# Adaptively normalised block with gated convolution and bidirectional recurrent branches, float32

A Trainium2 kernel in Tile, and a series of changes to it. Each change is traced through the code, then its result is given.

A start section computes the modulation vectors from `wada`, normalises `xcat` into `xr_` and splits it into the float32r pairs `xh` and `xl`, while six early projections accumulate in `acc0`. After that `slot` runs 154 weight blocks in the order of `block_order`: each block is two `raw` loads, two splits into `whi` and `wlo`, and 48 matmuls into one PSUM bank, with loads three blocks and splits two blocks ahead. VectorE and ScalarE work of the recurrence, the convolution and the layer norm waits in the queue `side`, from which `run_side` takes items after each half of a slot according to a cost budget. `gt_step` computes `gth` one round per slot, and the last loop applies it, adds the input and forms the final norm. Tile derives the semaphores from the tile accesses, and the slots of each tag limit how far one engine may run ahead of another.

## The inputs

The reference program's inputs, by name, type and shape:

~~~text
x: float32 [1, 256, 2048]
c: float32 [1, 2048]
ctx: float32 [1, 256, 2048]
c_ctx: float32 [2048]
w_ada: float32 [1, 2048, 6144]
b_ada: float32 [1, 6144]
norm_g: float32 [1, 2048]
w_in: float32 [1, 2048, 14336]
b_in: float32 [1, 14336]
conv_dw: float32 [1, 31, 2048]
conv_dw_b: float32 [1, 2048]
conv_ln_g: float32 [1, 2048]
conv_ln_b: float32 [1, 2048]
w_conv_out: float32 [1, 2048, 2048]
rnn_conv: float32 [1, 2, 4, 2048]
rnn_conv_b: float32 [1, 2, 2048]
rnn_w_r: float32 [1, 2, 16, 128, 128]
rnn_b_r: float32 [1, 2, 2048]
rnn_w_i: float32 [1, 2, 16, 128, 128]
rnn_b_i: float32 [1, 2, 2048]
rnn_lam: float32 [1, 2, 2048]
w_rnn_out: float32 [1, 2048, 2048]
w_o: float32 [1, 2048, 2048]
final_g: float32 [2048]
~~~

## The kernel

This version passes the check below.

~~~python
from collections import deque
from contextlib import ExitStack
import concourse.bass as bass
import concourse.tile as tile
from concourse import mybir
from concourse._compat import with_exitstack
F32 = mybir.dt.float32
F32R = mybir.dt.float32r
AF = mybir.ActivationFunctionType
ALU = mybir.AluOpType
PSUM = bass.MemoryType.PSUM
ADD, MUL, SUB = ALU.add, ALU.mult, ALU.subtract
P = 128
KT = 16
T = 256
GW = 64
CW = 31
NEARLY = 6
XRB = 5
EPS = 1e-6
BUD_XR, BUD_ZR, BUD, BUD_LN = 10.5, 3.0, 3.0, 2.6
BA, BG, BZC, BXR, BZR, BGC, BGR = 0, 16, 32, 48, 64, 80, 96
_PCOLS = {}
_n = 0
for _name, _w in (("b_in", 112), ("b_ada", 96), ("norm_g", 32), ("dw", KT * CW), ("dwb", KT), ("lng", KT),
                  ("lnb", KT), ("rconv", 2 * 4 * KT), ("rcb", 2 * KT), ("br", 2 * KT), ("bi", 2 * KT),
                  ("lam", 2 * KT), ("fg", KT), ("sel", 2), ("cc", 2 * KT)):
    _PCOLS[_name] = (_n, _w)
    _n += _w
NPAR = _n
def block_order():
    seq = [("in", BXR + m) for m in range(NEARLY, KT)]
    seq += [("in", BZR + m) for m in range(KT)]
    seq += [("in", BGR + m) for m in range(KT)]
    for m in range(KT):
        seq += [("in", BA + m), ("in", BG + m)]
    seq += [("rnn", m) for m in range(KT)]
    seq += [("in", BZC + m) for m in range(KT)]
    seq += [("in", BGC + m) for m in range(KT)]
    seq += [("conv", m) for m in range(KT)]
    seq += [("o", m) for m in range(KT)]
    return seq
@with_exitstack
def block_kernel(ctx, tc, xcat, par, wada, wearly, wall, wgate, out):
    nc = tc.nc
    V, A, PE, SP = nc.vector, nc.scalar, nc.tensor, nc.sync
    const = ctx.enter_context(tc.tile_pool(name="const", bufs=1))
    wraw_p = ctx.enter_context(tc.tile_pool(name="wraw", bufs=4))
    whl_p = ctx.enter_context(tc.tile_pool(name="whl", bufs=4))
    ps = ctx.enter_context(tc.tile_pool(name="ps", bufs=6, space=PSUM))
    ps1 = ctx.enter_context(tc.tile_pool(name="ps1", bufs=1, space=PSUM))
    def psum(name):
        return ps.tile([P, 512], F32, tag="b", name=name)
    pt = const.tile([P, NPAR], F32, name="pt")
    SP.dma_start(out=pt, in_=par)
    def pc(name, i, n=1):
        a, w = _PCOLS[name]
        return pt[:, a + i:a + i + n]
    def pall(name):
        a, w = _PCOLS[name]
        return pt[:, a:a + w]
    ones = const.tile([P, P], F32, name="ones")
    V.memset(ones, 1.0 / 2048.0)
    epst = const.tile([P, 1], F32, name="epst")
    V.memset(epst, EPS)
    csil = const.tile([P, KT, 32], F32, name="csil")
    V.memset(csil, 0.0)
    A.activation(out=csil[:, :, 0:2], in_=pall("cc").rearrange("p (k v) -> p k v", v=2), func=AF.Silu)
    sh2 = const.tile([P, KT, 2], F32, name="sh2")
    sc2 = const.tile([P, KT, 2], F32, name="sc2")
    gth = const.tile([P, KT, 2], F32, name="gth")
    hbin = const.tile([P, 112], F32, name="hbin")
    V.tensor_scalar(out=hbin, in0=pall("b_in"), scalar1=0.5, scalar2=None, op0=MUL)
    hdw = pall("dw")
    V.tensor_scalar(out=hdw, in0=hdw, scalar1=0.5, scalar2=None, op0=MUL)
    hbr = const.tile([P, 2 * KT], F32, name="hbr")
    V.tensor_scalar(out=hbr, in0=pall("br"), scalar1=0.5, scalar2=None, op0=MUL)
    hbi = const.tile([P, 2 * KT], F32, name="hbi")
    V.tensor_scalar(out=hbi, in0=pall("bi"), scalar1=0.5, scalar2=None, op0=MUL)
    m4sp = const.tile([P, 2 * KT], F32, name="m4sp")
    p2sp = const.tile([P, 2 * KT], F32, name="p2sp")
    sp_a = const.tile([P, 2 * KT], F32, name="sp_a")
    sp_b = const.tile([P, 2 * KT], F32, name="sp_b")
    sp_c = const.tile([P, 2 * KT], F32, name="sp_c")
    lam = pall("lam")
    A.activation(out=sp_a, in_=lam, func=AF.Abs)
    A.activation(out=sp_a, in_=sp_a, func=AF.Exp, scale=-1.0)
    V.tensor_scalar(out=sp_b, in0=sp_a, scalar1=2.0, scalar2=None, op0=ADD)
    V.reciprocal(out=sp_b, in_=sp_b)
    V.tensor_tensor(out=sp_a, in0=sp_a, in1=sp_b, op=MUL)
    V.tensor_tensor(out=sp_b, in0=sp_a, in1=sp_a, op=MUL)
    V.tensor_scalar(out=sp_c, in0=sp_b, scalar1=1.0 / 17, scalar2=1.0 / 15, op0=MUL, op1=ADD)
    for d in (13, 11, 9, 7, 5, 3, 1):
        V.tensor_tensor(out=sp_c, in0=sp_c, in1=sp_b, op=MUL)
        V.tensor_scalar(out=sp_c, in0=sp_c, scalar1=1.0 / d, scalar2=None, op0=ADD)
    V.tensor_tensor(out=sp_c, in0=sp_c, in1=sp_a, op=MUL)
    V.tensor_scalar(out=sp_a, in0=lam, scalar1=-1.0, scalar2=0.0, op0=MUL, op1=ALU.max)
    V.scalar_tensor_tensor(out=sp_c, in0=sp_c, scalar=2.0, in1=sp_a, op0=MUL, op1=ADD)
    V.tensor_scalar(out=m4sp, in0=sp_c, scalar1=-4.0, scalar2=None, op0=MUL)
    V.tensor_scalar(out=p2sp, in0=sp_c, scalar1=2.0, scalar2=None, op0=MUL)
    xh = const.tile([P, KT, 2, T], F32R, name="xh")
    xl = const.tile([P, KT, 2, T], F32R, name="xl")
    hp = const.tile([P, 2 * KT, T], F32, name="hp")
    hbuf, p2 = hp[:, :KT, :], hp[:, KT:, :]
    xr_ = hp.rearrange("p (k s) t -> p k (s t)", s=2)
    def split(hi, lo, src):
        A.activation(out=hi, in_=src, func=AF.Copy)
        V.tensor_tensor(out=lo, in0=src, in1=hi.bitcast(F32), op=SUB)
    def load(src):
        raw = wraw_p.tile([P, 1024], F32, tag="raw", name="raw")
        SP.dma_start(out=raw, in_=src)
        return raw
    def wsplit(raw):
        hi = whl_p.tile([P, 1024], F32R, tag="whi", name="whi")
        lo = whl_p.tile([P, 1024], F32R, tag="wlo", name="wlo")
        split(hi, lo, raw)
        return hi, lo
    def rsqrt(dst, tmp, src):
        A.activation(out=dst, in_=src, func=AF.Sqrt, bias=epst)
        V.reciprocal(out=dst, in_=dst)
        V.tensor_tensor(out=tmp, in0=dst, in1=dst, op=MUL)
        V.scalar_tensor_tensor(out=tmp, in0=src, scalar=EPS, in1=tmp, op0=ADD, op1=MUL)
        V.tensor_scalar(out=tmp, in0=tmp, scalar1=-0.5, scalar2=1.5, op0=MUL, op1=ADD)
        V.tensor_tensor(out=dst, in0=dst, in1=tmp, op=MUL)
    def ada_mms(acc, raw, rnd):
        for i in range(2):
            k = 2 * rnd + i
            q = k % 4
            PE.matmul(out=acc[32 * q:32 * q + 32, :], lhsT=csil[:, k, :], rhs=raw[:, 512 * i:512 * i + 512],
                      start=(k < 4), stop=(k >= 12), tile_position=(0, 32 * q))
    def ada_fin(acc, row_p, g):
        row = row_p.tile([P, 512], F32, tag="row", name="row", bufs=1)
        V.tensor_copy(row, acc)
        tp = ps1.tile([P, 4, 2], F32, tag="tp", name="tp")
        for i in range(4):
            PE.matmul(out=tp[:, i, :], lhsT=row[:, 128 * i:128 * i + 128], rhs=pall("sel"), start=True, stop=True)
        j, grp = g % 4, g // 4
        dst = (sh2, sc2, gth)[grp][:, 4 * j:4 * j + 4, :]
        V.tensor_tensor(out=dst, in0=tp, in1=pc("b_ada", 8 * g, 8).rearrange("p (k v) -> p k v", v=2), op=ADD)
        if grp == 1:
            V.scalar_tensor_tensor(out=dst, in0=dst, scalar=1.0,
                                   in1=pc("norm_g", 8 * j, 8).rearrange("p (k v) -> p k v", v=2),
                                   op0=ADD, op1=MUL)
        if grp == 2:
            V.tensor_scalar(out=dst, in0=dst, scalar1=0.5, scalar2=None, op0=MUL)
    def mm3(acc, first, last, triples):
        n = len(triples)
        for i, (w, x) in enumerate(triples):
            PE.matmul(out=acc, lhsT=w, rhs=x, start=(first and i == 0), stop=(last and i == n - 1))
    acc0 = [psum(f"xr{m}") for m in range(NEARLY)]
    with ExitStack() as st:
        sp = st.enter_context(tc.tile_pool(name="start", bufs=1))
        ada_p = st.enter_context(tc.tile_pool(name="ada", bufs=8))
        row_p = st.enter_context(tc.tile_pool(name="row", bufs=2))
        for i in range(4):
            SP.dma_start(out=xr_[:, 4 * i:4 * i + 4, :], in_=xcat[:, 4 * i:4 * i + 4, :])
        ms = ps1.tile([P, 512], F32, tag="tp", name="ms")
        for k in range(KT):
            sq = row_p.tile([P, 512], F32, tag="sq", name="sq")
            A.activation(out=sq, in_=xr_[:, k, :], func=AF.Square)
            PE.matmul(out=ms, lhsT=ones, rhs=sq, start=(k == 0), stop=(k == KT - 1))
        rinv = sp.tile([P, 512], F32, name="rinv")
        rtmp = sp.tile([P, 512], F32, name="rtmp")
        rms = sp.tile([P, 512], F32, name="rms")
        V.tensor_copy(rms, ms)
        rsqrt(rinv, rtmp, rms)
        def early(j, wt):
            for k in range(4 * j, 4 * j + 4):
                xk = xr_[:, k, :]
                V.tensor_tensor(out=xk, in0=xk, in1=rinv, op=MUL)
                for s in range(2):
                    V.tensor_scalar(out=xk[:, T * s:T * s + T], in0=xk[:, T * s:T * s + T],
                                    scalar1=sc2[:, k, 1 - s:2 - s], scalar2=sh2[:, k, 1 - s:2 - s],
                                    op0=MUL, op1=ADD)
                split(xh[:, k].rearrange("p s t -> p (s t)"), xl[:, k].rearrange("p s t -> p (s t)"), xk)
            w2 = [wsplit(w) for w in wt]
            def products(m):
                hi, lo = w2[m // 2]
                tr3 = []
                for kk in range(4):
                    c = 512 * (m % 2) + 128 * kk
                    k = 4 * j + kk
                    tr3 += [(hi[:, c:c + 128], xh[:, k]), (hi[:, c:c + 128], xl[:, k])]
                for kk in range(4):
                    c = 512 * (m % 2) + 128 * kk
                    tr3 += [(lo[:, c:c + 128], xh[:, 4 * j + kk])]
                mm3(acc0[m].rearrange("p (s t) -> p s t", s=2), j == 0, j == 3, tr3)
            return [lambda m=m: products(m) for m in range(NEARLY)]
        todo = []
        for j in range(4):
            for i, g in enumerate((4 + j, j)):
                acc = ps1.tile([P, 512], F32, tag="ada", name="ada")
                for rnd in range(8):
                    raw = ada_p.tile([P, 1024], F32, tag="ada", name="adaraw")
                    SP.dma_start(out=raw, in_=wada[g, rnd])
                    ada_mms(acc, raw, rnd)
                    if rnd % 3 == 1 and todo:
                        todo.pop(0)()
                ada_fin(acc, row_p, g)
            for f in todo:
                f()
            todo = early(j, [load(wearly[j, i]) for i in range(NEARLY // 2)])
        s = 0
        for f in todo:
            f()
    seq = block_order()
    NS = len(seq)
    raws, parts = {}, {}
    def stage_load(s):
        if s < NS:
            raws[s] = [load(wall[s, h]) for h in range(2)]
    def stage_split(s, h):
        if s < NS:
            parts[s, h] = wsplit(raws[s][h])
    def block_mms(s, acc, movh, movl, half):
        hi, lo = parts.pop((s, half))
        tr3 = []
        for kk in range(8):
            k = 8 * half + kk
            w = hi[:, 128 * kk:128 * kk + 128]
            tr3 += [(w, movh(k)), (w, movl(k))]
        for kk in range(8):
            tr3 += [(lo[:, 128 * kk:128 * kk + 128], movh(8 * half + kk))]
        mm3(acc, half == 0, half == 1, tr3)
    both = (lambda k: xh[:, k], lambda k: xl[:, k])
    lat = (lambda k: xh[:, k, 1, :], lambda k: xl[:, k, 1, :])
    ctxp = (lambda k: xh[:, k, 0, :], lambda k: xl[:, k, 0, :])
    side = deque()
    carry = [0.0]
    def run_side(budget):
        carry[0] += budget
        while side and carry[0] > 0:
            cost, f = side.popleft()
            f()
            carry[0] -= cost
        if not side:
            carry[0] = min(carry[0], 0.0)
    ph1 = ExitStack()
    rp = ph1.enter_context(tc.tile_pool(name="rnn", bufs=2))
    XR, GW_, HU = {}, {}, {}
    emitted = [-1]
    have_h, have_z = set(), set()
    def seg(t, d):
        v = t.rearrange("p (s t) -> p s t", s=2)
        return v if d == 0 else v[:, ::-1, :]
    def tap(d, j, m):
        return pc("rconv", (d * 4 + j) * KT + m)
    def r_evac(m, acc):
        while emitted[0] < 2 * (m - XRB) + 2:
            run_side(0.5)
        xr = XR[m] = rp.tile([P, 2, T], F32, tag="xr", name="xr", bufs=XRB)
        A.activation(out=xr, in_=acc.rearrange("p (s t) -> p s t", s=2), func=AF.Identity,
                     bias=pc("b_in", BXR + m))
        for h in (2 * m, 2 * m + 1):
            r_tick(h)
        if m == KT - 1:
            for h in range(2 * KT, 2 * KT + 5):
                r_tick(h)
    def r_first(h):
        m, d = h // 2, h % 2
        xc = rp.tile([P, 512], F32, tag="xc", name="xc", bufs=5)
        HU[h] = {"xc": xc}
        A.activation(out=seg(xc, d), in_=XR[m], func=AF.Identity, scale=tap(d, 0 if d else 3, m),
                     bias=pc("rcb", d * KT + m))
        if d == 0:
            gw = GW_[m] = rp.tile([P, 512], F32, tag="gw", name="gw", bufs=1)
            SP.dma_start(out=gw, in_=wgate[m])
    def r_tap(h, j):
        m, d = h // 2, h % 2
        xr, xc = XR[m], seg(HU[h]["xc"], d)
        if d == 0:
            o, i, w = xc[:, :, j:], xr[:, :, :T - j], tap(0, 3 - j, m)
        else:
            o, i, w = xc[:, :, :T - j], xr[:, :, j:], tap(1, j, m)
        V.scalar_tensor_tensor(out=o, in0=i, scalar=w, in1=o, op0=MUL, op1=ADD)
    def r_split_hi(h):
        m, d = h // 2, h % 2
        u = HU[h]
        u["ch"] = rp.tile([P, 512], F32R, tag="ch", name="ch", bufs=2)
        u["cl"] = rp.tile([P, 512], F32R, tag="cl", name="cl", bufs=2)
        A.activation(out=u["ch"], in_=u["xc"], func=AF.Copy)
    def r_split_g(m):
        gh = rp.tile([P, 512], F32R, tag="gh", name="gh", bufs=1)
        gl = rp.tile([P, 512], F32R, tag="gl", name="gl", bufs=1)
        split(gh, gl, GW_[m])
        GW_[m] = (gh, gl)
    def r_split_lo(h):
        u = HU[h]
        V.tensor_tensor(out=u["cl"], in0=u["xc"], in1=u["ch"].bitcast(F32), op=SUB)
    def r_gates(h):
        m, d = h // 2, h % 2
        u = HU[h]
        gh, gl = GW_[m]
        ch, cl = u["ch"], u["cl"]
        u["tr"] = rp.tile([P, 512], F32, tag="tr", name="tr", bufs=4)
        u["ti"] = rp.tile([P, 512], F32, tag="ti", name="ti", bufs=3)
        u["a"] = rp.tile([P, 512], F32, tag="a", name="a", bufs=2)
        i = h % 2 * KT + m
        for q, dst, hb in ((0, u["tr"], hbr), (1, u["ti"], hbi)):
            acc = psum("gate")
            c = 128 * (2 * d + q)
            mm3(acc, True, True, [(gh[:, c:c + 128], ch), (gh[:, c:c + 128], cl), (gl[:, c:c + 128], ch)])
            A.activation(out=dst, in_=acc, func=AF.Tanh, scale=0.5, bias=hb[:, i:i + 1])
        A.activation(out=u["a"], in_=u["tr"], func=AF.Exp, scale=m4sp[:, i:i + 1], bias=m4sp[:, i:i + 1])
        A.activation(out=u["tr"], in_=u["tr"], func=AF.Tanh, scale=p2sp[:, i:i + 1], bias=p2sp[:, i:i + 1])
        if d == 1:
            for g in (h - 1, h):
                A.activation(out=HU[g]["tr"], in_=HU[g]["tr"], func=AF.Sqrt)
    def r_mul(h, i):
        u = HU[h]
        if i == 0:
            V.scalar_tensor_tensor(out=u["tr"], in0=u["a"], scalar=1.0, in1=u["tr"], op0=ADD, op1=MUL)
        elif i == 1:
            V.scalar_tensor_tensor(out=u["ti"], in0=u["ti"], scalar=1.0, in1=u["xc"], op0=ADD, op1=MUL)
        else:
            V.tensor_tensor(out=u["ti"], in0=u["ti"], in1=u["tr"], op=MUL)
    def r_scan(h):
        u = HU[h]
        r = (lambda t: t) if h % 2 == 0 else (lambda t: t[:, ::-1])
        V.tensor_tensor_scan(out=r(u["tr"]), data0=r(u["a"]), data1=r(u["ti"]), initial=0.0, op0=MUL, op1=ADD)
    def r_sum(h):
        m = h // 2
        f, b = HU.pop(h - 1)["tr"], HU.pop(h)["tr"]
        del XR[m], GW_[m]
        have_h.add(m)
        if m not in have_z:
            V.tensor_tensor(out=hbuf[:, m], in0=f[:, T:], in1=b[:, :T], op=ADD)
        else:
            hs = rp.tile([P, T], F32, tag="hs", name="hs", bufs=1)
            V.tensor_tensor(out=hs, in0=f[:, T:], in1=b[:, :T], op=ADD)
            hz_product(m, hs)
    def hz_product(m, other):
        V.scalar_tensor_tensor(out=other, in0=other, scalar=0.25, in1=hbuf[:, m], op0=MUL, op1=MUL)
        split(xh[:, m, 0, :], xl[:, m, 0, :], other)
    def r_tick(t):
        s5, s3, s2, s1 = (x if 0 <= x < 2 * KT else None for x in (t - 5, t - 3, t - 2, t - 1))
        def add(x, cost, f, *args):
            if x is not None:
                side.append((cost, lambda: f(x, *args)))
        add(s2, 0.0, r_split_hi)
        add(s5, 0.66, r_mul, 0)
        add(s1, 0.66, r_tap, 1)
        add(s5, 0.66, r_mul, 1)
        add(s1, 0.66, r_tap, 2)
        add(s5, 0.6, r_mul, 2)
        add(s1, 0.66, r_tap, 3)
        add(s5, 0.6, r_scan)
        add(s2, 0.6, r_split_lo)
        if s5 is not None and s5 % 2:
            add(s5, 1.2, r_sum)
        add(s3, 0.0, r_gates)
        if s2 is not None and s2 % 2 == 0:
            side.append((0.6, lambda: r_split_g(s2 // 2)))
        if t < 2 * KT:
            side.append((0.0, lambda: r_first(t)))
        side.append((0.0, lambda: emitted.__setitem__(0, t)))
    def evac_zr(m, acc):
        tz = rp.tile([P, T], F32, tag="tz", name="tz", bufs=2)
        zz = hbuf[:, m] if m not in have_h else rp.tile([P, T], F32, tag="hs", name="zz", bufs=1)
        A.activation(out=tz, in_=acc, func=AF.Tanh, scale=0.5, bias=hbin[:, BZR + m:BZR + m + 1])
        A.activation(out=zz, in_=acc, func=AF.Identity, bias=pc("b_in", BZR + m))
        V.scalar_tensor_tensor(out=zz, in0=tz, scalar=1.0, in1=zz, op0=ADD, op1=MUL)
        have_z.add(m)
        if m in have_h:
            hz_product(m, zz)
    gt = {"n": None}
    def gt_step():
        n = gt["n"]
        if n is None or n >= 32:
            return
        if n % 8 == 0:
            gt["acc"] = ps1.tile([P, 512], F32, tag="ada", name="ada")
        raw = tp2.tile([P, 1024], F32, tag="gtraw", name="gtraw")
        SP.dma_start(out=raw, in_=wada[8 + n // 8, n % 8])
        ada_mms(gt["acc"], raw, n % 8)
        if n % 8 == 7:
            ada_fin(gt["acc"], tp2, 8 + n // 8)
        gt["n"] = n + 1
    def slot(s, mov, N, budget):
        acc = psum(f"acc{s}")
        view = acc[:, :N] if N == T else acc.rearrange("p (s t) -> p s t", s=2)
        stage_load(s + 3)
        for h in range(2):
            block_mms(s, view, *mov, h)
            stage_split(s + 2, h)
            run_side(budget / 2)
        gt_step()
        return acc if N == 512 else acc[:, :N]
    s = 0
    for i in range(2):
        stage_load(i)
        for h in range(2):
            stage_split(i, h)
    stage_load(2)
    for m in range(NEARLY):
        r_evac(m, acc0[m])
    for m in range(NEARLY, KT):
        r_evac(m, slot(s, both, 512, BUD_XR))
        s += 1
    for m in range(KT):
        evac_zr(m, slot(s, lat, T, BUD_ZR))
        s += 1
    for m in range(KT):
        acc = slot(s, lat, T, BUD)
        A.activation(out=p2[:, m], in_=acc, func=AF.Tanh, scale=0.5, bias=hbin[:, BGR + m:BGR + m + 1])
        s += 1
    run_side(1e9)
    ph1.close()
    ph2 = ExitStack()
    cp = ph2.enter_context(tc.tile_pool(name="conv", bufs=1))
    tp2 = ph2.enter_context(tc.tile_pool(name="ctmp", bufs=2))
    vb = hbuf
    cv = cp.tile([P, KT, T], F32, name="cv")
    zc = cp.tile([P, KT, T], F32, name="zc")
    tgc = vb
    av = {}
    def conv_ops(ms):
        ops = []
        def first(m):
            A.activation(out=cv[:, m], in_=vb[:, m], func=AF.Identity,
                         scale=hdw[:, m * CW + 15:m * CW + 16], bias=pc("dwb", m))
        def tapop(m, j):
            d = j - 15
            n = GW - abs(d)
            o0, i0 = max(0, -d), max(0, d)
            o = cv[:, m].rearrange("p (r c) -> p r c", c=GW)[:, :, o0:o0 + n]
            i = vb[:, m].rearrange("p (r c) -> p r c", c=GW)[:, :, i0:i0 + n]
            V.scalar_tensor_tensor(out=o, in0=i, scalar=hdw[:, m * CW + j:m * CW + j + 1], in1=o, op0=MUL, op1=ADD)
        for m in ms:
            ops.append((0.0, lambda m=m: first(m)))
        for j in range(CW):
            if j != 15:
                for m in ms:
                    ops.append((0.37, lambda m=m, j=j: tapop(m, j)))
        return ops
    def evac_a(m, acc):
        av[m] = tp2.tile([P, T], F32, tag="av", name="av")
        A.activation(out=av[m], in_=acc, func=AF.Identity, bias=pc("b_in", BA + m))
    def evac_g(m, acc):
        tg = tp2.tile([P, T], F32, tag="tg", name="tg")
        A.activation(out=tg, in_=acc, func=AF.Tanh, scale=0.5, bias=hbin[:, BG + m:BG + m + 1])
        V.scalar_tensor_tensor(out=vb[:, m], in0=tg, scalar=1.0, in1=av.pop(m), op0=ADD, op1=MUL)
    gt["n"] = 0
    for m in range(KT):
        evac_a(m, slot(s, lat, T, BUD))
        s += 1
        evac_g(m, slot(s, lat, T, BUD))
        if m % 2:
            side.extend(conv_ops((m - 1, m)))
        s += 1
    for m in range(KT):
        acc = slot(s, ctxp, T, BUD)
        V.scalar_tensor_tensor(out=p2[:, m], in0=p2[:, m], scalar=1.0, in1=acc, op0=ADD, op1=MUL)
        s += 1
    for m in range(KT):
        acc = slot(s, lat, T, BUD)
        A.activation(out=zc[:, m], in_=acc, func=AF.Silu, bias=pc("b_in", BZC + m))
        s += 1
    run_side(1e9)
    rstd = tp2.tile([P, T], F32, tag="rstd", name="rstd", bufs=1)
    mean = tp2.tile([P, T], F32, tag="mean", name="mean", bufs=1)
    var = tp2.tile([P, T], F32, tag="var", name="var", bufs=1)
    mps = ps1.tile([P, T], F32, tag="tp", name="mps")
    for m in range(KT):
        PE.matmul(out=mps, lhsT=ones, rhs=cv[:, m], start=(m == 0), stop=(m == KT - 1))
    V.tensor_copy(mean, mps)
    vps = ps1.tile([P, T], F32, tag="tp", name="vps")
    lsq = {}
    def ln_center(m):
        V.tensor_tensor(out=cv[:, m], in0=cv[:, m], in1=mean, op=SUB)
        sq = tp2.tile([P, T], F32, tag="sq", name="sq", bufs=3)
        A.activation(out=sq, in_=cv[:, m], func=AF.Square)
        lsq[m] = sq
        ln_var(m - 2)
    def ln_var(m):
        if m >= 0:
            PE.matmul(out=vps, lhsT=ones, rhs=lsq.pop(m), start=(m == 0), stop=(m == KT - 1))
    def ln_rstd():
        ln_var(KT - 2)
        ln_var(KT - 1)
        V.tensor_copy(var, vps)
        rsqrt(rstd, mean, var)
    def ln_a(m):
        V.tensor_tensor(out=cv[:, m], in0=cv[:, m], in1=rstd, op=MUL)
        A.activation(out=cv[:, m], in_=cv[:, m], func=AF.Silu, scale=pc("lng", m), bias=pc("lnb", m))
    def ln_b(m):
        V.tensor_tensor(out=cv[:, m], in0=cv[:, m], in1=zc[:, m], op=MUL)
        split(xh[:, m, 0, :], xl[:, m, 0, :], cv[:, m])
    for m in range(KT):
        side.append((0.4, lambda m=m: ln_center(m)))
    side.append((5.0, ln_rstd))
    for m in range(KT + 1):
        if m < KT:
            side.append((0.4, lambda m=m: ln_a(m)))
        if m:
            side.append((0.8, lambda m=m: ln_b(m - 1)))
    for m in range(KT):
        acc = slot(s, lat, T, BUD_LN)
        A.activation(out=tgc[:, m], in_=acc, func=AF.Tanh, scale=0.5, bias=hbin[:, BGC + m:BGC + m + 1])
        s += 1
    run_side(1e9)
    for m in range(KT):
        acc = slot(s, ctxp, T, 0.0)
        V.scalar_tensor_tensor(out=tgc[:, m], in0=tgc[:, m], scalar=1.0, in1=acc, op0=ADD, op1=MUL)
        V.tensor_tensor(out=p2[:, m], in0=p2[:, m], in1=tgc[:, m], op=ADD)
        split(xh[:, m, 1, :], xl[:, m, 1, :], p2[:, m])
        s += 1
    fps = ps1.tile([P, T], F32, tag="tp", name="fps")
    for m in range(KT):
        xt = tp2.tile([P, T], F32, tag="xt", name="xt")
        SP.dma_start(out=xt, in_=xcat[:, m, T:])
        acc = slot(s, lat, T, 0.0)
        V.scalar_tensor_tensor(out=vb[:, m], in0=acc, scalar=gth[:, m, 0:1], in1=xt, op0=MUL, op1=ADD)
        sq = tp2.tile([P, T], F32, tag="sq", name="sq", bufs=3)
        A.activation(out=sq, in_=vb[:, m], func=AF.Square)
        if m:
            PE.matmul(out=fps, lhsT=ones, rhs=sqp, start=(m == 1), stop=False)
        sqp = sq
        A.activation(out=vb[:, m], in_=vb[:, m], func=AF.Copy, scale=pc("fg", m))
        s += 1
    PE.matmul(out=fps, lhsT=ones, rhs=sqp, start=False, stop=True)
    V.tensor_copy(var, fps)
    rsqrt(rstd, mean, var)
    for i in range(4):
        o = vb[:, 4 * i:4 * i + 4]
        V.tensor_tensor(out=o, in0=o, in1=rstd.unsqueeze(1).to_broadcast([P, 4, T]), op=MUL)
        SP.dma_start(out=out[:, 4 * i:4 * i + 4, :], in_=o)
    ph2.close()
def _pack(i):
    import numpy as np
    def cols(a):
        a = np.asarray(a)
        return np.moveaxis(a.reshape(a.shape[:-1] + (-1, P)), -1, 0)
    sel = np.zeros((P, 2), np.float32)
    for q in range(4):
        for v in range(2):
            sel[32 * q + v, v] = 1.0
    two = lambda a: np.repeat(cols(a)[:, :, None], 2, axis=2)
    cc = np.stack([cols(i["c"][0]), cols(i["c_ctx"])], axis=2)
    parts = {
        "b_in": cols(i["b_in"][0]), "b_ada": two(i["b_ada"][0]), "norm_g": two(i["norm_g"][0]),
        "dw": np.moveaxis(cols(i["conv_dw"][0]), 1, 2), "dwb": cols(i["conv_dw_b"][0]),
        "lng": cols(i["conv_ln_g"][0]), "lnb": cols(i["conv_ln_b"][0]),
        "rconv": cols(i["rnn_conv"][0]), "rcb": cols(i["rnn_conv_b"][0]), "br": cols(i["rnn_b_r"][0]),
        "bi": cols(i["rnn_b_i"][0]), "lam": cols(i["rnn_lam"][0]), "fg": cols(i["final_g"]),
        "sel": sel, "cc": cc,
    }
    par = np.concatenate([parts[n].reshape(P, -1) for n in _PCOLS], axis=1)
    xcat = np.concatenate([cols(i["ctx"][0]).transpose(0, 2, 1), cols(i["x"][0]).transpose(0, 2, 1)], axis=2)
    wada = i["w_ada"][0].reshape(8, 2, P, 12, 512).transpose(3, 0, 2, 1, 4).reshape(12, 8, P, 1024)
    def tiles(w):
        return w.reshape(KT, P, -1, P).transpose(2, 1, 0, 3)
    mats = {"in": tiles(i["w_in"][0]), "conv": tiles(i["w_conv_out"][0]), "rnn": tiles(i["w_rnn_out"][0]),
            "o": tiles(i["w_o"][0])}
    wall = np.stack([mats[a][m].reshape(P, 2, 1024).transpose(1, 0, 2) for a, m in block_order()])
    e = mats["in"][BXR:BXR + NEARLY].reshape(NEARLY // 2, 2, P, 4, 4 * P)
    wearly = e.transpose(3, 0, 2, 1, 4).reshape(4, NEARLY // 2, P, 1024)
    g = np.stack([i["rnn_w_r"][0], i["rnn_w_i"][0]], axis=1)
    wgate = g.transpose(2, 3, 0, 1, 4).reshape(KT, P, 512)
    return {"xcat": xcat, "par": par, "wada": wada, "wearly": wearly, "wall": wall, "wgate": wgate}
def kernel(**inputs):
    import numpy as _np
    import concourse.bacc as _bacc
    import concourse.tile as _tile
    from concourse import mybir as _mybir
    from concourse.bass_utils import run_bass_kernel_spmd as _run
    nc = _bacc.Bacc("TRN2", target_bir_lowering=False, num_devices=1)
    arrays, args = {}, []
    for name, a in _pack({k: _np.asarray(v) for k, v in inputs.items()}).items():
        a = _np.ascontiguousarray(a)
        arrays[f"in_{name}_dram"] = a
        args.append(nc.dram_tensor(f"in_{name}_dram", a.shape, _mybir.dt.from_np(a.dtype), kind="ExternalInput").ap())
    args.append(nc.dram_tensor("out_0_dram", (P, KT, T), _mybir.dt.float32, kind="ExternalOutput").ap())
    with _tile.TileContext(nc) as tc:
        with tc.manual_schedule():
            block_kernel(tc, *args)
    r = _run(nc, [arrays], core_ids=[0])
    o = r.results[0]["out_0_dram"]
    return _np.ascontiguousarray(o.transpose(2, 1, 0).reshape(1, T, KT * P))
~~~

## The check

Each version is built for the chip and then run in the instruction-level simulator with its race detector on. The run must end, and the outputs must be finite and agree with the reference within bounds. A version can fail by a data race (a PSUM bank conflict among them), a semaphore race, a deadlock, NaN or inf, wrong values, a read of memory that it has not written, or a refusal by the build. The simulator fills memory that was never written with NaN and refuses most reads of bytes that still belong to an earlier tile. Tile gives a tile its slot at its first write; tiles of one tag take their slots in the order in which the code first writes them, while other ready work may be reordered; a deadlock over slots is found when the kernel is built.

## Change 1, to the kernel above

~~~diff
--- before.py
+++ after.py
@@ -499,11 +499,18 @@
         A.activation(out=tgc[:, m], in_=acc, func=AF.Tanh, scale=0.5, bias=hbin[:, BGC + m:BGC + m + 1])
         s += 1
     run_side(1e9)
+    def gt_chunk(g):
+        acc = ps1.tile([P, 512], F32, tag="ada", name="ada")
+        for rnd in range(8):
+            ada_mms(acc, load(wada[g, rnd]), rnd)
+        ada_fin(acc, tp2, g)
     for m in range(KT):
         acc = slot(s, ctxp, T, 0.0)
         V.scalar_tensor_tensor(out=tgc[:, m], in0=tgc[:, m], scalar=1.0, in1=acc, op0=ADD, op1=MUL)
         V.tensor_tensor(out=p2[:, m], in0=p2[:, m], in1=tgc[:, m], op=ADD)
         split(xh[:, m, 1, :], xl[:, m, 1, :], p2[:, m])
+        if m % 4 == 1:
+            gt_chunk(8 + m // 4)
         s += 1
     fps = ps1.tile([P, T], F32, tag="tp", name="fps")
     for m in range(KT):
@@ -511,14 +518,11 @@
         SP.dma_start(out=xt, in_=xcat[:, m, T:])
         acc = slot(s, lat, T, 0.0)
         V.scalar_tensor_tensor(out=vb[:, m], in0=acc, scalar=gth[:, m, 0:1], in1=xt, op0=MUL, op1=ADD)
-        sq = tp2.tile([P, T], F32, tag="sq", name="sq", bufs=3)
+        sq = tp2.tile([P, T], F32, tag="sq", name="sq")
         A.activation(out=sq, in_=vb[:, m], func=AF.Square)
-        if m:
-            PE.matmul(out=fps, lhsT=ones, rhs=sqp, start=(m == 1), stop=False)
-        sqp = sq
+        PE.matmul(out=fps, lhsT=ones, rhs=sq, start=(m == 0), stop=(m == KT - 1))
         A.activation(out=vb[:, m], in_=vb[:, m], func=AF.Copy, scale=pc("fg", m))
         s += 1
-    PE.matmul(out=fps, lhsT=ones, rhs=sqp, start=False, stop=True)
     V.tensor_copy(var, fps)
     rsqrt(rstd, mean, var)
     for i in range(4):
~~~

This adds `gt_chunk`, which computes `gth` inside the conv-output loop while the existing `gt_step` calls remain, and accumulates `fps` directly from a `sq` tile requested with the pool's default `bufs`. Two things are to be checked: whether the `raw` slots suffice for the loads of `gt_chunk` beside those `stage_load` holds, and whether tag `sq` may be requested with different `bufs` in `ln_center` and the last loop.

Each `slot(s, ctxp, T, 0.0)` issues `stage_load(s + 3)` and splits both halves of block s+2. On return tag `raw` holds block s+3's two tiles, and two of its four slots are free. The eight loads of a `gt_chunk` pass through those two: each tile is read by the two matmuls of `ada_mms` that follow its load. `gt_step` takes nothing here, because its `n` reached 32 in the 32 slots of the `evac_a`/`evac_g` loop. The `raw` slots suffice.

Both requests for `sq` go to `tp2`, opened with `bufs=2`. `ln_center` asks sixteen times with `bufs=3`, and the `run_side(1e9)` ahead of `gt_chunk` empties `side`, so all sixteen requests precede the last loop. That loop asks `tp2.tile([P, T], F32, tag="sq", name="sq")`, which means two. Tiles of one tag in a pool share one set of slots, and a set has one count. Three is already fixed, so the first trip of the last loop makes a request that contradicts it, and the kernel cannot be built.

Verdict: the build refuses it.

Result: the version was refused by the build.

~~~text
AssertionError: In a pool, same tags must have the same bufs, align_bytes and offset, but bufs 2 != 3 or align_bytes 32 != 32 or offset None != None for sq
  line 580, in kernel: block_kernel(tc, *args)
  line 521, in block_kernel: sq = tp2.tile([P, T], F32, tag="sq", name="sq")
~~~

## Change 2, to the kernel above

~~~diff
--- before.py
+++ after.py
@@ -129,7 +129,7 @@
             PE.matmul(out=acc[32 * q:32 * q + 32, :], lhsT=csil[:, k, :], rhs=raw[:, 512 * i:512 * i + 512],
                       start=(k < 4), stop=(k >= 12), tile_position=(0, 32 * q))
     def ada_fin(acc, row_p, g):
-        row = row_p.tile([P, 512], F32, tag="row", name="row", bufs=1)
+        row = row_p.tile([P, 512], F32, tag="row", name="row")
         V.tensor_copy(row, acc)
         tp = ps1.tile([P, 4, 2], F32, tag="tp", name="tp")
         for i in range(4):
@@ -370,9 +370,7 @@
             return
         if n % 8 == 0:
             gt["acc"] = ps1.tile([P, 512], F32, tag="ada", name="ada")
-        raw = tp2.tile([P, 1024], F32, tag="gtraw", name="gtraw")
-        SP.dma_start(out=raw, in_=wada[8 + n // 8, n % 8])
-        ada_mms(gt["acc"], raw, n % 8)
+        ada_mms(gt["acc"], load(wada[8 + n // 8, n % 8]), n % 8)
         if n % 8 == 7:
             ada_fin(gt["acc"], tp2, 8 + n // 8)
         gt["n"] = n + 1
@@ -380,6 +378,7 @@
         acc = psum(f"acc{s}")
         view = acc[:, :N] if N == T else acc.rearrange("p (s t) -> p s t", s=2)
         stage_load(s + 3)
+        gt_step()
         for h in range(2):
             block_mms(s, view, *mov, h)
             stage_split(s + 2, h)
~~~

This gives `row` the pool's default two slots, loads the `gt_step` weights through the shared `raw` tag instead of `gtraw`, and calls `gt_step` before the `block_mms` loop in `slot`. Two things are to be checked: whether the `raw` tile of `gt_step` can get a slot without waiting on work queued behind its own matmuls, and whether the second `row` slot fits in SBUF in both pools.

`slot` first issues `stage_load(s + 3)`, after which tag `raw` (`bufs=4`) holds blocks s+2 and s+3, two tiles each. The split halves of blocks s and s+1 hold all four `whi` slots. In the first slot after `gt["n"] = 0`, the added call of `gt_step` (the old call after the loop stays) then asks for a fifth `raw`.

A `raw` slot falls free through `stage_split(s + 2, 0)`, which must first get a `whi` slot, and that one is freed by the first half of `block_mms(s, ...)`. Under `tc.manual_schedule()` TensorE keeps the code's order, and the Trainium skill's page "TensorE: Matmul & The Clock Gate" has matmuls start and complete in program order. The `ada_mms` matmuls now stand ahead of `block_mms`. They wait for the fifth `raw`, it for the split, the split for `whi`, and `whi` for products queued behind `ada_mms`. The circle is closed.

The `row` slot adds 2 KiB per partition. In `tp2` the dropped `gtraw` pair returns 8 KiB, and the start section stays below 200 KiB, so it fits.

Verdict: it deadlocks.

Result: the version deadlocked.

~~~text
DeadlockException: Deadlock detected!
Tile whi_4830 (needed by I-4832, InstActivation from kernel.py::107) is waiting for a slot of tag 'whi' (without tag= or offset=, a tile's tag is its name) of pool 'whl' (bufs=4); all of that tag's slots are held by whi_4692, whi_4720, whi_4754, whi_4782.
Tile raw_4802 (needed by I-4803, InstDMACopy from kernel.py::111) is waiting for a slot of tag 'raw' (without tag= or offset=, a tile's tag is its name) of pool 'wraw' (bufs=4); all of that tag's slots are held by raw_4726, raw_4728, raw_4797, raw_4799.
If the tiles on a line above must be live at the same time, raise bufs= for their tag or give some of them another tag.
  line 573, in kernel: with _tile.TileContext(nc) as tc:
~~~

## Change 3, to the kernel above

~~~diff
--- before.py
+++ after.py
@@ -370,9 +370,7 @@
             return
         if n % 8 == 0:
             gt["acc"] = ps1.tile([P, 512], F32, tag="ada", name="ada")
-        raw = tp2.tile([P, 1024], F32, tag="gtraw", name="gtraw")
-        SP.dma_start(out=raw, in_=wada[8 + n // 8, n % 8])
-        ada_mms(gt["acc"], raw, n % 8)
+        ada_mms(gt["acc"], load(wada[8 + n // 8, n % 8]), n % 8)
         if n % 8 == 7:
             ada_fin(gt["acc"], tp2, 8 + n // 8)
         gt["n"] = n + 1
~~~

This makes `gt_step` fetch its `wada` chunks through `load`, so that they share the four `raw` slots with the block weights, and drops the `gtraw` tile. Two things are to be checked: whether every `raw` slot that `gt_step` and the next `stage_load` need falls free through work already issued, and whether all rounds reach `gt["acc"]` before `ada_fin` reads it.

When the loop over `h` in `slot` ends, both halves of block s+2 have been split, so of the four `raw` slots only block s+3 keeps two. `gt_step` takes a third. The next slot's `stage_load(s + 4)` takes the fourth and then the one `gt_step` used. The readers that free the latter are two `ada_mms` matmuls, already issued behind `block_mms`; they need their own DMA, `csil` and `gt["acc"]`, all from earlier lines. No slot waits on later work.

`n` runs from 0 to 31 over the 32 slots of the `evac_a`/`evac_g` loop. Eight rounds give k = 0 to 15, so each 32-row strip gets four matmuls, with `start` at k < 4 and `stop` at k >= 12. The Trainium skill's page "PSUM — Partial Sum Buffer" states that groups in different quadrants of a bank are independent, so no start clears another strip. `ada_fin` stands after round 7, and its `V.tensor_copy(row, acc)` reads what all 16 wrote, so Tile orders it after them.

Verdict: it passes the check.

Result: the version passed the check.

## Change 4, on top of change 3

~~~diff
--- before.py
+++ after.py
@@ -129,7 +129,7 @@
             PE.matmul(out=acc[32 * q:32 * q + 32, :], lhsT=csil[:, k, :], rhs=raw[:, 512 * i:512 * i + 512],
                       start=(k < 4), stop=(k >= 12), tile_position=(0, 32 * q))
     def ada_fin(acc, row_p, g):
-        row = row_p.tile([P, 512], F32, tag="row", name="row", bufs=1)
+        row = row_p.tile([P, 512], F32, tag="row", name="row")
         V.tensor_copy(row, acc)
         tp = ps1.tile([P, 4, 2], F32, tag="tp", name="tp")
         for i in range(4):
@@ -152,6 +152,13 @@
         sp = st.enter_context(tc.tile_pool(name="start", bufs=1))
         ada_p = st.enter_context(tc.tile_pool(name="ada", bufs=8))
         row_p = st.enter_context(tc.tile_pool(name="row", bufs=2))
+        def ada_chunk(g):
+            acc = ps1.tile([P, 512], F32, tag="ada", name="ada")
+            for rnd in range(8):
+                raw = ada_p.tile([P, 1024], F32, tag="ada", name="adaraw")
+                SP.dma_start(out=raw, in_=wada[g, rnd])
+                ada_mms(acc, raw, rnd)
+            ada_fin(acc, row_p, g)
         for i in range(4):
             SP.dma_start(out=xr_[:, 4 * i:4 * i + 4, :], in_=xcat[:, 4 * i:4 * i + 4, :])
         ms = ps1.tile([P, 512], F32, tag="tp", name="ms")
@@ -363,33 +370,20 @@
         have_z.add(m)
         if m in have_h:
             hz_product(m, zz)
-    gt = {"n": None}
-    def gt_step():
-        n = gt["n"]
-        if n is None or n >= 32:
-            return
-        if n % 8 == 0:
-            gt["acc"] = ps1.tile([P, 512], F32, tag="ada", name="ada")
-        ada_mms(gt["acc"], load(wada[8 + n // 8, n % 8]), n % 8)
-        if n % 8 == 7:
-            ada_fin(gt["acc"], tp2, 8 + n // 8)
-        gt["n"] = n + 1
     def slot(s, mov, N, budget):
         acc = psum(f"acc{s}")
         view = acc[:, :N] if N == T else acc.rearrange("p (s t) -> p s t", s=2)
-        stage_load(s + 3)
+        stage_load(s + 2)
         for h in range(2):
             block_mms(s, view, *mov, h)
-            stage_split(s + 2, h)
+            stage_split(s + 1, h)
             run_side(budget / 2)
-        gt_step()
         return acc if N == 512 else acc[:, :N]
     s = 0
-    for i in range(2):
-        stage_load(i)
-        for h in range(2):
-            stage_split(i, h)
-    stage_load(2)
+    stage_load(0)
+    for h in range(2):
+        stage_split(0, h)
+    stage_load(1)
     for m in range(NEARLY):
         r_evac(m, acc0[m])
     for m in range(NEARLY, KT):
@@ -438,7 +432,6 @@
         tg = tp2.tile([P, T], F32, tag="tg", name="tg")
         A.activation(out=tg, in_=acc, func=AF.Tanh, scale=0.5, bias=hbin[:, BG + m:BG + m + 1])
         V.scalar_tensor_tensor(out=vb[:, m], in0=tg, scalar=1.0, in1=av.pop(m), op0=ADD, op1=MUL)
-    gt["n"] = 0
     for m in range(KT):
         evac_a(m, slot(s, lat, T, BUD))
         s += 1
@@ -454,6 +447,7 @@
         acc = slot(s, lat, T, BUD)
         A.activation(out=zc[:, m], in_=acc, func=AF.Silu, bias=pc("b_in", BZC + m))
         s += 1
+    print("conv left", sum(c for c, _ in side))
     run_side(1e9)
     rstd = tp2.tile([P, T], F32, tag="rstd", name="rstd", bufs=1)
     mean = tp2.tile([P, T], F32, tag="mean", name="mean", bufs=1)
@@ -463,19 +457,12 @@
         PE.matmul(out=mps, lhsT=ones, rhs=cv[:, m], start=(m == 0), stop=(m == KT - 1))
     V.tensor_copy(mean, mps)
     vps = ps1.tile([P, T], F32, tag="tp", name="vps")
-    lsq = {}
     def ln_center(m):
         V.tensor_tensor(out=cv[:, m], in0=cv[:, m], in1=mean, op=SUB)
-        sq = tp2.tile([P, T], F32, tag="sq", name="sq", bufs=3)
+        sq = tp2.tile([P, T], F32, tag="sq", name="sq")
         A.activation(out=sq, in_=cv[:, m], func=AF.Square)
-        lsq[m] = sq
-        ln_var(m - 2)
-    def ln_var(m):
-        if m >= 0:
-            PE.matmul(out=vps, lhsT=ones, rhs=lsq.pop(m), start=(m == 0), stop=(m == KT - 1))
+        PE.matmul(out=vps, lhsT=ones, rhs=sq, start=(m == 0), stop=(m == KT - 1))
     def ln_rstd():
-        ln_var(KT - 2)
-        ln_var(KT - 1)
         V.tensor_copy(var, vps)
         rsqrt(rstd, mean, var)
     def ln_a(m):
@@ -497,11 +484,18 @@
         A.activation(out=tgc[:, m], in_=acc, func=AF.Tanh, scale=0.5, bias=hbin[:, BGC + m:BGC + m + 1])
         s += 1
     run_side(1e9)
+    def gt_chunk(g):
+        acc = ps1.tile([P, 512], F32, tag="ada", name="ada")
+        for rnd in range(8):
+            ada_mms(acc, load(wada[g, rnd]), rnd)
+        ada_fin(acc, tp2, g)
     for m in range(KT):
         acc = slot(s, ctxp, T, 0.0)
         V.scalar_tensor_tensor(out=tgc[:, m], in0=tgc[:, m], scalar=1.0, in1=acc, op0=ADD, op1=MUL)
         V.tensor_tensor(out=p2[:, m], in0=p2[:, m], in1=tgc[:, m], op=ADD)
         split(xh[:, m, 1, :], xl[:, m, 1, :], p2[:, m])
+        if m % 4 == 1:
+            gt_chunk(8 + m // 4)
         s += 1
     fps = ps1.tile([P, T], F32, tag="tp", name="fps")
     for m in range(KT):
@@ -509,14 +503,11 @@
         SP.dma_start(out=xt, in_=xcat[:, m, T:])
         acc = slot(s, lat, T, 0.0)
         V.scalar_tensor_tensor(out=vb[:, m], in0=acc, scalar=gth[:, m, 0:1], in1=xt, op0=MUL, op1=ADD)
-        sq = tp2.tile([P, T], F32, tag="sq", name="sq", bufs=3)
+        sq = tp2.tile([P, T], F32, tag="sq", name="sq")
         A.activation(out=sq, in_=vb[:, m], func=AF.Square)
-        if m:
-            PE.matmul(out=fps, lhsT=ones, rhs=sqp, start=(m == 1), stop=False)
-        sqp = sq
+        PE.matmul(out=fps, lhsT=ones, rhs=sq, start=(m == 0), stop=(m == KT - 1))
         A.activation(out=vb[:, m], in_=vb[:, m], func=AF.Copy, scale=pc("fg", m))
         s += 1
-    PE.matmul(out=fps, lhsT=ones, rhs=sqp, start=False, stop=True)
     V.tensor_copy(var, fps)
     rsqrt(rstd, mean, var)
     for i in range(4):
~~~

This shortens the weight prefetch in `slot` by one block, replaces `gt_step` with `gt_chunk` in the conv-output loop, drops the delayed square-sum matmuls, and adds an uncalled `ada_chunk`, a second `row` slot and a print. Two things are to be checked: whether `parts` holds each block's split weights when `block_mms` pops them, and whether `raw` has slots for `gt_chunk` beside the pending `stage_load` tiles.

Ahead of the first slot, block 0 is loaded and split and block 1 is loaded. Slot s issues `stage_load(s + 2)` and, after each half of `block_mms`, `stage_split(s + 1, h)`, whose `raws` entry the preceding slot, or for s = 0 the line `stage_load(1)`, made. `parts[s, h]` is therefore set one slot before `parts.pop((s, half))` takes it. Two halves of block s and two of s+1 fill exactly four `whi` and four `wlo` slots.

`raw` peaks at four tiles, blocks s+1 and s+2, and the two splits bring it to two. `gt_chunk` follows `slot`, so its eight loads share two slots, each freed by the two `ada_mms` matmuls printed after the load. The calls at m = 1, 5, 9 and 13 fill all of `gth` before the last loop reads it.

Both `sq` requests in `tp2` now omit `bufs`, so they agree on two, and each square's matmul follows directly. `row` also has two slots in both pools, and SBUF use stays below 200 KiB in either section. `ada_chunk` and the `print` issue nothing.

Verdict: it passes the check.

Result: the version passed the check.

## Change 5, on top of change 4

~~~diff
--- before.py
+++ after.py
@@ -171,7 +171,10 @@
         rms = sp.tile([P, 512], F32, name="rms")
         V.tensor_copy(rms, ms)
         rsqrt(rinv, rtmp, rms)
-        def early(j, wt):
+        for j in range(4):
+            ada_chunk(j)
+            ada_chunk(4 + j)
+            wt = [load(wearly[j, i]) for i in range(NEARLY // 2)]
             for k in range(4 * j, 4 * j + 4):
                 xk = xr_[:, k, :]
                 V.tensor_tensor(out=xk, in0=xk, in1=rinv, op=MUL)
@@ -180,36 +183,19 @@
                                     scalar1=sc2[:, k, 1 - s:2 - s], scalar2=sh2[:, k, 1 - s:2 - s],
                                     op0=MUL, op1=ADD)
                 split(xh[:, k].rearrange("p s t -> p (s t)"), xl[:, k].rearrange("p s t -> p (s t)"), xk)
-            w2 = [wsplit(w) for w in wt]
-            def products(m):
-                hi, lo = w2[m // 2]
-                tr3 = []
-                for kk in range(4):
-                    c = 512 * (m % 2) + 128 * kk
-                    k = 4 * j + kk
-                    tr3 += [(hi[:, c:c + 128], xh[:, k]), (hi[:, c:c + 128], xl[:, k])]
-                for kk in range(4):
-                    c = 512 * (m % 2) + 128 * kk
-                    tr3 += [(lo[:, c:c + 128], xh[:, 4 * j + kk])]
-                mm3(acc0[m].rearrange("p (s t) -> p s t", s=2), j == 0, j == 3, tr3)
-            return [lambda m=m: products(m) for m in range(NEARLY)]
-        todo = []
-        for j in range(4):
-            for i, g in enumerate((4 + j, j)):
-                acc = ps1.tile([P, 512], F32, tag="ada", name="ada")
-                for rnd in range(8):
-                    raw = ada_p.tile([P, 1024], F32, tag="ada", name="adaraw")
-                    SP.dma_start(out=raw, in_=wada[g, rnd])
-                    ada_mms(acc, raw, rnd)
-                    if rnd % 3 == 1 and todo:
-                        todo.pop(0)()
-                ada_fin(acc, row_p, g)
-            for f in todo:
-                f()
-            todo = early(j, [load(wearly[j, i]) for i in range(NEARLY // 2)])
-        s = 0
-        for f in todo:
-            f()
+            for i in range(NEARLY // 2):
+                hi, lo = wsplit(wt[i])
+                for b in range(2):
+                    m = 2 * i + b
+                    tr3 = []
+                    for kk in range(4):
+                        c = 512 * b + 128 * kk
+                        k = 4 * j + kk
+                        tr3 += [(hi[:, c:c + 128], xh[:, k]), (hi[:, c:c + 128], xl[:, k])]
+                    for kk in range(4):
+                        c = 512 * b + 128 * kk
+                        tr3 += [(lo[:, c:c + 128], xh[:, 4 * j + kk])]
+                    mm3(acc0[m].rearrange("p (s t) -> p s t", s=2), j == 0, j == 3, tr3)
     seq = block_order()
     NS = len(seq)
     raws, parts = {}, {}
@@ -447,7 +433,6 @@
         acc = slot(s, lat, T, BUD)
         A.activation(out=zc[:, m], in_=acc, func=AF.Silu, bias=pc("b_in", BZC + m))
         s += 1
-    print("conv left", sum(c for c, _ in side))
     run_side(1e9)
     rstd = tp2.tile([P, T], F32, tag="rstd", name="rstd", bufs=1)
     mean = tp2.tile([P, T], F32, tag="mean", name="mean", bufs=1)
~~~

This replaces the deferred `early` and `todo` scheme with a straight loop that runs `ada_chunk(j)`, `ada_chunk(4 + j)`, the modulation, the weight splits and the early products in turn, and removes the print. Two things are to be checked: whether `sh2` and `sc2` hold their values for the four `k` before the modulation reads them, and whether `raw`, `whi` and `wlo` slots fall free in the order the loop needs.

`ada_chunk(j)` ends in `ada_fin` with `grp` 0 and writes `sh2[:, 4 * j:4 * j + 4, :]`; `ada_chunk(4 + j)` has `grp` 1 and writes the same range of `sc2`, including the step that adds 1 and multiplies by `norm_g`. Both calls stand before `for k in range(4 * j, 4 * j + 4)`, whose `V.tensor_scalar` reads only those four k. Tile sees the writes and the reads on the same tiles and orders them, so the values hold.

One trip loads three `raw` tiles into four slots, and its three `wsplit` calls read them before the next trip loads again. Its three `whi` and `wlo` pairs, also of four slots, are read by the products printed right after each split. Every write that needs a slot waits for readers on earlier lines. `ada_chunk` loads through its own tag of eight slots and takes no `raw`.

Each `acc0[m]` gets 12 products per j, started at j == 0 and stopped at j == 3. The name `s`, reused by the inner loop, is set to 0 again before `stage_load(0)`.

Verdict: it passes the check.

Result: the version passed the check.

## Change 6, to the kernel above

~~~diff
--- before.py
+++ after.py
@@ -456,6 +456,7 @@
         acc = slot(s, lat, T, BUD)
         A.activation(out=zc[:, m], in_=acc, func=AF.Silu, bias=pc("b_in", BZC + m))
         s += 1
+    print("conv left", sum(c for c, _ in side))
     run_side(1e9)
     rstd = tp2.tile([P, T], F32, tag="rstd", name="rstd", bufs=1)
     mean = tp2.tile([P, T], F32, tag="mean", name="mean", bufs=1)
@@ -465,19 +466,12 @@
         PE.matmul(out=mps, lhsT=ones, rhs=cv[:, m], start=(m == 0), stop=(m == KT - 1))
     V.tensor_copy(mean, mps)
     vps = ps1.tile([P, T], F32, tag="tp", name="vps")
-    lsq = {}
     def ln_center(m):
         V.tensor_tensor(out=cv[:, m], in0=cv[:, m], in1=mean, op=SUB)
-        sq = tp2.tile([P, T], F32, tag="sq", name="sq", bufs=3)
+        sq = tp2.tile([P, T], F32, tag="sq", name="sq")
         A.activation(out=sq, in_=cv[:, m], func=AF.Square)
-        lsq[m] = sq
-        ln_var(m - 2)
-    def ln_var(m):
-        if m >= 0:
-            PE.matmul(out=vps, lhsT=ones, rhs=lsq.pop(m), start=(m == 0), stop=(m == KT - 1))
+        PE.matmul(out=vps, lhsT=ones, rhs=sq, start=(m == 0), stop=(m == KT - 1))
     def ln_rstd():
-        ln_var(KT - 2)
-        ln_var(KT - 1)
         V.tensor_copy(var, vps)
         rsqrt(rstd, mean, var)
     def ln_a(m):
~~~

This issues the `vps` matmul inside `ln_center` directly after the Square instead of two steps later, requests that `sq` with the pool's default `bufs`, and prints the remaining side cost. Two things are to be checked: whether tag `sq` may be requested with different `bufs` in `ln_center` and the last loop, and whether `vps` has received all `KT` squares before `ln_rstd` copies it.

`tp2` is opened with `bufs=2`. `ln_center` now requests `tp2.tile([P, T], F32, tag="sq", name="sq")`, which means two slots, and its sixteen calls run from `side`, emptied by the `run_side(1e9)` after the `tgc` loop. The last loop still requests `tp2.tile([P, T], F32, tag="sq", name="sq", bufs=3)` from the same pool under the same tag. A tag has one set of slots and so one count. Two was fixed by `ln_center`; the first trip of the last loop asks for three. The two requests contradict each other, and the build stops at the later one.

The accumulation itself is in order. `side` holds the sixteen `ln_center` items ahead of `ln_rstd` and gives them out from the left. Each issues its `vps` matmul directly after its Square, with `start` at m == 0 and `stop` at m == KT - 1, so all 16 stand before `V.tensor_copy(var, vps)`. The `print` only sums costs while the kernel is traced. What decides is the count of slots for `sq`.

Verdict: the build refuses it.

Result: the version was refused by the build.

~~~text
AssertionError: In a pool, same tags must have the same bufs, align_bytes and offset, but bufs 3 != 2 or align_bytes 32 != 32 or offset None != None for sq
  line 570, in kernel: block_kernel(tc, *args)
  line 508, in block_kernel: sq = tp2.tile([P, T], F32, tag="sq", name="sq", bufs=3)
~~~

## Change 7, on top of change 4

~~~diff
--- before.py
+++ after.py
@@ -171,7 +171,10 @@
         rms = sp.tile([P, 512], F32, name="rms")
         V.tensor_copy(rms, ms)
         rsqrt(rinv, rtmp, rms)
-        def early(j, wt):
+        for j in range(4):
+            ada_chunk(j)
+            ada_chunk(4 + j)
+            wt = [load(wearly[j, i]) for i in range(NEARLY // 2)]
             for k in range(4 * j, 4 * j + 4):
                 xk = xr_[:, k, :]
                 V.tensor_tensor(out=xk, in0=xk, in1=rinv, op=MUL)
@@ -180,36 +183,19 @@
                                     scalar1=sc2[:, k, 1 - s:2 - s], scalar2=sh2[:, k, 1 - s:2 - s],
                                     op0=MUL, op1=ADD)
                 split(xh[:, k].rearrange("p s t -> p (s t)"), xl[:, k].rearrange("p s t -> p (s t)"), xk)
-            w2 = [wsplit(w) for w in wt]
-            def products(m):
-                hi, lo = w2[m // 2]
-                tr3 = []
-                for kk in range(4):
-                    c = 512 * (m % 2) + 128 * kk
-                    k = 4 * j + kk
-                    tr3 += [(hi[:, c:c + 128], xh[:, k]), (hi[:, c:c + 128], xl[:, k])]
-                for kk in range(4):
-                    c = 512 * (m % 2) + 128 * kk
-                    tr3 += [(lo[:, c:c + 128], xh[:, 4 * j + kk])]
-                mm3(acc0[m].rearrange("p (s t) -> p s t", s=2), j == 0, j == 3, tr3)
-            return [lambda m=m: products(m) for m in range(NEARLY)]
-        todo = []
-        for j in range(4):
-            for i, g in enumerate((4 + j, j)):
-                acc = ps1.tile([P, 512], F32, tag="ada", name="ada")
-                for rnd in range(8):
-                    raw = ada_p.tile([P, 1024], F32, tag="ada", name="adaraw")
-                    SP.dma_start(out=raw, in_=wada[g, rnd])
-                    ada_mms(acc, raw, rnd)
-                    if rnd % 3 == 1 and todo:
-                        todo.pop(0)()
-                ada_fin(acc, row_p, g)
-            for f in todo:
-                f()
-            todo = early(j, [load(wearly[j, i]) for i in range(NEARLY // 2)])
-        s = 0
-        for f in todo:
-            f()
+            for i in range(NEARLY // 2):
+                hi, lo = wsplit(wt[i])
+                for b in range(2):
+                    m = 2 * i + b
+                    tr3 = []
+                    for kk in range(4):
+                        c = 512 * b + 128 * kk
+                        k = 4 * j + kk
+                        tr3 += [(hi[:, c:c + 128], xh[:, k]), (hi[:, c:c + 128], xl[:, k])]
+                    for kk in range(4):
+                        c = 512 * b + 128 * kk
+                        tr3 += [(lo[:, c:c + 128], xh[:, 4 * j + kk])]
+                    mm3(acc0[m].rearrange("p (s t) -> p s t", s=2), j == 0, j == 3, tr3)
     seq = block_order()
     NS = len(seq)
     raws, parts = {}, {}
~~~

This replaces the deferred `early` and `todo` scheme with a straight loop over `j` that calls `ada_chunk` twice, modulates four `k` slices, splits the early weights and issues their products at once. Two things are to be checked: whether each `acc0[m]` receives every product once with its start and stop at the right `j`, and whether `sc2` and `sh2` are written before the slices that use them.

`m = 2 * i + b` with i from 0 to 2 and b from 0 to 1 names each of the six `acc0` tiles once per j. Its `tr3` has 12 entries, eight with `hi` against `xh` and `xl` and four with `lo` against `xh`, for k = 4j to 4j+3. Four trips give 48 matmuls that cover k = 0 to 15 once. `mm3` sets `start` on the first entry of j == 0 and `stop` on the last of j == 3. Each tile is 512 float32 per partition, a whole bank, so a start in one bank leaves the other five sums alone.

`ada_chunk(j)` writes `sh2` and `ada_chunk(4 + j)` writes `sc2`, both for k = 4j to 4j+3, and both calls stand before the modulation of exactly those slices. Tile orders those reads behind the writes.

A trip uses three of the four `raw`, `whi` and `wlo` slots, and their readers all stand before the next trip's writes. The inner `s` is overwritten by `s = 0` ahead of `stage_load(0)`.

Verdict: it passes the check.

Result: the version passed the check.

## Change 8, on top of change 4

~~~diff
--- before.py
+++ after.py
@@ -171,7 +171,10 @@
         rms = sp.tile([P, 512], F32, name="rms")
         V.tensor_copy(rms, ms)
         rsqrt(rinv, rtmp, rms)
-        def early(j, wt):
+        for j in range(4):
+            ada_chunk(j)
+            ada_chunk(4 + j)
+            wt = [load(wearly[j, i]) for i in range(NEARLY // 2)]
             for k in range(4 * j, 4 * j + 4):
                 xk = xr_[:, k, :]
                 V.tensor_tensor(out=xk, in0=xk, in1=rinv, op=MUL)
@@ -180,36 +183,19 @@
                                     scalar1=sc2[:, k, 1 - s:2 - s], scalar2=sh2[:, k, 1 - s:2 - s],
                                     op0=MUL, op1=ADD)
                 split(xh[:, k].rearrange("p s t -> p (s t)"), xl[:, k].rearrange("p s t -> p (s t)"), xk)
-            w2 = [wsplit(w) for w in wt]
-            def products(m):
-                hi, lo = w2[m // 2]
-                tr3 = []
-                for kk in range(4):
-                    c = 512 * (m % 2) + 128 * kk
-                    k = 4 * j + kk
-                    tr3 += [(hi[:, c:c + 128], xh[:, k]), (hi[:, c:c + 128], xl[:, k])]
-                for kk in range(4):
-                    c = 512 * (m % 2) + 128 * kk
-                    tr3 += [(lo[:, c:c + 128], xh[:, 4 * j + kk])]
-                mm3(acc0[m].rearrange("p (s t) -> p s t", s=2), j == 0, j == 3, tr3)
-            return [lambda m=m: products(m) for m in range(NEARLY)]
-        todo = []
-        for j in range(4):
-            for i, g in enumerate((4 + j, j)):
-                acc = ps1.tile([P, 512], F32, tag="ada", name="ada")
-                for rnd in range(8):
-                    raw = ada_p.tile([P, 1024], F32, tag="ada", name="adaraw")
-                    SP.dma_start(out=raw, in_=wada[g, rnd])
-                    ada_mms(acc, raw, rnd)
-                    if rnd % 3 == 1 and todo:
-                        todo.pop(0)()
-                ada_fin(acc, row_p, g)
-            for f in todo:
-                f()
-            todo = early(j, [load(wearly[j, i]) for i in range(NEARLY // 2)])
-        s = 0
-        for f in todo:
-            f()
+            for i in range(NEARLY // 2):
+                hi, lo = wsplit(wt[i])
+                for b in range(2):
+                    m = 2 * i + b
+                    tr3 = []
+                    for kk in range(4):
+                        c = 512 * b + 128 * kk
+                        k = 4 * j + kk
+                        tr3 += [(hi[:, c:c + 128], xh[:, k]), (hi[:, c:c + 128], xl[:, k])]
+                    for kk in range(4):
+                        c = 512 * b + 128 * kk
+                        tr3 += [(lo[:, c:c + 128], xh[:, 4 * j + kk])]
+                    mm3(acc0[m].rearrange("p (s t) -> p s t", s=2), j == 0, j == 3, tr3)
     seq = block_order()
     NS = len(seq)
     raws, parts = {}, {}
@@ -299,9 +285,9 @@
         u = HU[h]
         gh, gl = GW_[m]
         ch, cl = u["ch"], u["cl"]
-        u["tr"] = rp.tile([P, 512], F32, tag="tr", name="tr", bufs=4)
+        u["tr"] = rp.tile([P, 512], F32, tag="tr", name="tr", bufs=3)
         u["ti"] = rp.tile([P, 512], F32, tag="ti", name="ti", bufs=3)
-        u["a"] = rp.tile([P, 512], F32, tag="a", name="a", bufs=2)
+        u["a"] = rp.tile([P, 512], F32, tag="a", name="a", bufs=3)
         i = h % 2 * KT + m
         for q, dst, hb in ((0, u["tr"], hbr), (1, u["ti"], hbi)):
             acc = psum("gate")
@@ -344,7 +330,7 @@
         def add(x, cost, f, *args):
             if x is not None:
                 side.append((cost, lambda: f(x, *args)))
-        add(s2, 0.0, r_split_hi)
+        add(s2, 0.3 if t % 2 == 0 else 0.0, r_split_hi)
         add(s5, 0.66, r_mul, 0)
         add(s1, 0.66, r_tap, 1)
         add(s5, 0.66, r_mul, 1)
~~~

This straightens the start into one loop over `j`, gives `tr` three slots instead of four and `a` three instead of two, and adds cost to `r_split_hi` on even ticks. Two things are to be checked: whether at most three `tr` tiles are live when `r_gates` first writes a new one, and whether `sh2` and `sc2` are written before the start loop's modulation reads them.

`r_gates(h)` runs in tick h + 3 and first writes the `tr` of h. For odd h, `r_sum(h)` in tick h + 5 is the last reader of the `tr` of h - 1 and h, and within a tick it is queued ahead of `r_gates`. When `r_gates` takes an even h, the preceding tick has summed the pair h - 4 and h - 3, so h - 2 and h - 1 are live and h is the third. For an odd h, `r_sum(h - 2)` of the same tick comes first, and only h - 1 stays live. Three slots suffice, and every freeing read stands before the write. The `a` tag gains what `tr` gives up, so the pool keeps its size. The added 0.3 shifts items between slots, but `side` keeps their order.

`ada_chunk(j)` writes `sh2` and `ada_chunk(4 + j)` writes `sc2` for k = 4j to 4j+3. Both calls precede the modulation of those four slices, and Tile orders the reads behind the writes. The products then give each `acc0[m]` 12 entries per j, started at j == 0 and stopped at j == 3.

Verdict: it passes the check.

Result: the version passed the check.
